# A change to a kernel

A Trainium2 kernel in Tile for eight cores. Each change is traced through the code before it is run; then its result is given, and at the end why.

## The inputs

From the reference program:

~~~python
D_MODEL = 1024
BATCH = 1
SEQ = 512
DEPTH = 1
NSA_HEADS = 8
NSA_KV_GROUPS = 2
NSA_HPG = NSA_HEADS // NSA_KV_GROUPS
NSA_DK = 64
NSA_DV = 64
CMP_LEN = 32
CMP_STRIDE = 16
CMP_HIDDEN = 256
SLC_BLOCK = 64
SLC_TOPK = 16
WINDOW = 512
NSA_QCHUNK = 64
FORCED_SCORE = 1e4
ML_HEADS = 4
ML_DK = 128
ML_DV = 128
ML_CHUNK = 64
CONV_WIDTH = 4
D_FF = 4 * D_MODEL
REL_BUCKETS = 32
REL_MAX_DIST = 128
RMS_EPS = 1e-6
NSA_QW = NSA_HEADS * NSA_DK
NSA_KW = NSA_KV_GROUPS * NSA_DK
NSA_VW = NSA_KV_GROUPS * NSA_DV
NSA_OW = NSA_HEADS * NSA_DV
ML_QW = ML_HEADS * ML_DK
ML_VW = ML_HEADS * ML_DV
PROJ_WIDTHS = (NSA_QW, NSA_KW, NSA_VW, NSA_KW, NSA_VW, NSA_KW, NSA_VW, 3 * NSA_HEADS,
               ML_QW, ML_QW, ML_VW, ML_HEADS, ML_HEADS, ML_VW, 2 * D_MODEL)
D_PROJ = sum(PROJ_WIDTHS)
kernel_name = 'hybrid_nsa_mlstm_block'
_drawn_inputs = setup_float32
def setup_float32(seed: int = 0) -> dict:
    key = jax.random.key(0)
    keys = iter(jax.random.split(key, 40))
    def nrm(shape, scale):
        return jax.random.normal(next(keys), shape, jnp.float32) * scale
    L = DEPTH
    inp = {}
    inp['x'] = nrm((BATCH, SEQ, D_MODEL), 1.0)
    inp['norm1_g'] = 1.0 + nrm((L, D_MODEL), 0.01)
    inp['w_in'] = nrm((L, D_MODEL, D_PROJ), D_MODEL ** -0.5)
    inp['nsa_q_gain'] = 1.0 + nrm((L, NSA_DK), 0.01)
    inp['nsa_k_gain'] = 1.0 + nrm((L, 3, NSA_DK), 0.01)
    for name, d in (('k', NSA_DK), ('v', NSA_DV)):
        inp['cmp_' + name + '_pos'] = nrm((L, CMP_LEN, d), 0.1)
        inp['cmp_' + name + '_w1'] = nrm((L, CMP_LEN * d, CMP_HIDDEN), (CMP_LEN * d) ** -0.5)
        inp['cmp_' + name + '_b1'] = nrm((L, CMP_HIDDEN), 0.01)
        inp['cmp_' + name + '_w2'] = nrm((L, CMP_HIDDEN, d), CMP_HIDDEN ** -0.5)
        inp['cmp_' + name + '_b2'] = nrm((L, d), 0.01)
    inp['rel_table'] = nrm((REL_BUCKETS, NSA_HEADS), 0.5)
    inp['ml_conv_w'] = nrm((L, CONV_WIDTH, 2 * ML_QW), CONV_WIDTH ** -0.5)
    inp['ml_conv_b'] = nrm((L, 2 * ML_QW), 0.01)
    inp['ml_i_bias'] = nrm((L, ML_HEADS), 0.1)
    inp['ml_f_bias'] = jnp.linspace(3.0, 6.0, ML_HEADS, dtype=jnp.float32)[None, :] + nrm((L, ML_HEADS), 0.1)
    inp['w_branch_a'] = nrm((L, NSA_OW, D_MODEL), NSA_OW ** -0.5)
    inp['w_branch_b'] = nrm((L, ML_VW, D_MODEL), ML_VW ** -0.5)
    inp['w_out'] = nrm((L, D_MODEL, D_MODEL), D_MODEL ** -0.5)
    inp['norm2_g'] = 1.0 + nrm((L, D_MODEL), 0.01)
    inp['w_ff1'] = nrm((L, D_MODEL, D_FF), D_MODEL ** -0.5)
    inp['w_ff2'] = nrm((L, D_FF, D_MODEL), D_FF ** -0.5)
    return inp
def setup_float32(seed=0):
    import zlib
    import numpy as np
    out = dict(_drawn_inputs(seed))
    spreads = {}
    factors = {'norm1_g': 8.0,
     'nsa_q_gain': 8.0,
     'nsa_k_gain': 8.0,
     'cmp_k_pos': 8.0,
     'cmp_k_b1': 23.404,
     'cmp_k_b2': 64.0,
     'cmp_v_pos': 10.766,
     'cmp_v_b1': 64.0,
     'cmp_v_b2': 64.0,
     'ml_conv_b': 64.0,
     'ml_i_bias': 25.629,
     'norm2_g': 33.231}
    for name, (base, spread) in spreads.items():
        noise = np.random.default_rng([zlib.crc32(name.encode()), seed]).standard_normal(out[name].shape)
        drawn = base * np.exp(spread * noise) if base else spread * noise
        out[name] = __import__('jax').numpy.asarray(drawn.astype(out[name].dtype))
    for name, factor in factors.items():
        out[name] = (out[name] * factor).astype(out[name].dtype)
    return out
def setup_inputs():
    return {k: jnp.asarray(v).astype(jnp.bfloat16) for k, v in setup_float32(0).items()}
~~~

## The kernel

This version passes the check below. Parts that the changes do not touch are left out, as marked.

~~~python
import math
from contextlib import ExitStack
import ml_dtypes
import numpy as np
import concourse.bass as bass
from concourse import mybir
from concourse.kernels.custom_comms.mesh import (
    tile_mesh_allgather_device,
    tile_mesh_alltoall_device,
    tile_mesh_reducescatter_device,
)
G = [list(range(8))]
BF = mybir.dt.bfloat16
FR = mybir.dt.float32r
F32 = mybir.dt.float32
ALU = mybir.AluOpType
AF = mybir.ActivationFunctionType
AX = mybir.AxisListType
ALL8 = ("core_a", "core_b", "hbm")
NEG = -1e30
def input_shard_spec():
    q4 = ("core_b", "hbm")
# ... lines 23 to 35 left out
def _buckets(n):
    nf = np.maximum(n, 1).astype(np.float32)
    large = 16 + (np.log(nf / 16) / np.float32(math.log(8.0)) * 16).astype(np.int32)
    return np.where(n < 16, n, np.minimum(large, 31))
# ... lines 40 to 52 left out
def kernel(tc, ins, outs):
# ... lines 54 to 58 left out
    W = ins["w_in"][0].rearrange("(k p) f -> p k f", p=128)
    out = outs[0][0]
    V, S, T, Pl = nc.vector, nc.scalar, nc.tensor, nc.gpsimd
    with (
# ... lines 63 to 65 left out
        tc.tile_pool(name="dr", bufs=1, space=bass.MemoryType.DRAM) as dr,
    ):
        NB = {"s": 2, "t": 2, "m": 3, "y": 1}
        def bank(tag):
            return pp.tile([128, 512], F32, tag=tag, name="bk" + tag, bufs=NB[tag])
        def dep(a, b, kind):
            tc.add_manual_dep(a.ins, b.ins.name, mybir.DependencyInfo(kind, mybir.DependencyReason.DATA), reason="order")
        def zero(ap, start):
            return T.matmul(ap, z1[0:1, 0 : ap.shape[0]], z1[0:1, 0 : ap.shape[1]], start=start, stop=not start)
        wz = sb.tile([128, 512], BF, name="wz")
        V.memset(wz[:], 0.0)
        z1 = sb.tile([1, 512], BF, name="z1")
        V.memset(z1[:], 0.0)
        wt = []
        def warm(n):
            for _ in range(4 * n):
                T.matmul(wt[-1][:, 0:128], wz[:, 0:128], wz[:, 0:128], start=True, stop=True)
        bulk = []
        def big(dst, src):
            d = nc.sync.dma_start(out=dst, in_=src)
            if len(bulk) >= 2:
                dep(d, bulk[-2], mybir.DependencyClass.Sync)
            else:
                dep(d, wnd, mybir.DependencyClass.Sync)
            bulk.append(d)
            return d
        why = "partition_id is 0..7"
        def wl(eng, dst, base, dyn, n, pitch=None):
            if pitch is None:
                return eng.dma_start(out=dst, in_=W[:, :, bass.ds(dyn + base, n)])
            else:
                for j in range(2):
                    eng.dma_start(out=dst[:, :, j * n : j * n + n], in_=W[:, :, bass.ds(dyn + (base + j * pitch), n)])
        xT = sb.tile([128, 8, 512], BF, name="xT")
        wqs = sb.tile([128, 8, 192], BF, name="wqs", tag="wqs")
        wc = sb.tile([128, 8, 128], BF, name="wc", tag="wc")
        wn = sb.tile([128, 8, 261], BF, name="wn")
        wif = sb.tile([128, 8, 8], BF, name="wif")
        wqk = sb.tile([128, 8, 256], BF, name="wqk", tag="wqk")
        wmg = sb.tile([128, 8, 256], BF, name="wmg", tag="wmg")
        g1 = sb.tile([128, 8], BF, name="g1")
        cst = sb.tile([128, 5, 128], BF, name="cst")
# ... lines 108 to 110 left out
        S.add_instruction(mybir.InstLoadActFuncSet(name=nc.get_next_instruction_name(), engine=mybir.EngineType.Activation, act_func_set_id=6))
# ... lines 112 to 121 left out
        tab = sb.tile([32, 1], BF, name="tab")
        nc.gpsimd.dma_start(out=tab[:], in_=ins["rel_table"][:, :])
        oh = sb.tile([32, 512], BF, name="oh")
        nc.gpsimd.dma_start(out=oh[:], in_=oh_d[:])
        PM = sb.tile([64, 128], BF, name="PM")
        cbr = sb.tile([128, 2, 128], BF, name="cbr")
# ... lines 128 to 145 left out
        w2c = sb.tile([128, 128], BF, name="w2c")
        V.memset(w2c[:], 0.0)
        b2 = sb.tile([32, 128], BF, name="b2")
        ib = sb.tile([128, 2], BF, name="ib")
# ... lines 150 to 152 left out
        w1c = sb.tile([128, 32, 64], BF, name="w1c", tag="w1c")
# ... lines 154 to 159 left out
        wab = [sb.tile([128, 4, 1024], BF, name=f"wab{h}", tag=f"wab{h}") for h in range(2)]
        wf1 = sb.tile([128, 8, 1024], BF, name="wf1")
        wf2 = sb.tile([128, 8, 1024], BF, name="wf2")
# ... lines 163 to 166 left out
        with tc.manual_schedule(engines={mybir.EngineType.PE}), ExitStack() as head:
            ident, anti, utri, cmask, blk = (cst[:, i, :] for i in range(5))
            ones = sb.tile([128, 128], BF, name="ones")
            V.memset(ones[:], 1.0)
            onr = sb.tile([128, 512], BF, name="onr")
            V.memset(onr[:], 1.0)
            crow = sb.tile([128, 512], BF, name="crow")
            V.memset(crow[:], 0.0)
            id32 = sb.tile([128, 128], F32, name="id32")
            u32 = sb.tile([128, 128], F32, name="u32")
            on32 = sb.tile([128, 128], F32, name="on32")
            V.memset(on32[:], 1.0)
            eps = sb.tile([128, 1], F32, name="eps")
            V.memset(eps[:], 1e-6)
            e64f = sb.tile([128, 128], F32, name="e64f")
            V.memset(e64f[:], 64e-6 / 128)
            e64 = sb.tile([128, 128], FR, name="e64")
            V.tensor_copy(e64[:], e64f[:])
            e1 = sb.tile([1, 2], FR, name="e1")
            V.tensor_copy(e1[:], onr[0:1, 0:2])
            mh = sb.tile([128, 1], F32, name="mh")
            V.memset(mh[:], -0.5)
            def rsqrt(o, i):
                n = i.shape[-1] if len(i.shape) == 2 else None
                m = mh[0 : i.shape[0], 0 : int(np.prod(i.shape[1:]))]
                if len(i.shape) == 3:
                    m = m.rearrange("p (a b) -> p a b", b=i.shape[2])
                Pl.tensor_tensor(out=o, in0=i, in1=m, op=ALU.pow)
            def rel_bias():
                fp = bank("y")
                T.matmul(fp[0:1, :], tab[:, 0:1], oh[:, :], start=True, stop=True)
                return fp
            fv = sb.tile([1, 1024], BF, name="fv")
            V.memset(fv[:, 512:1024], NEG)
            X = sb.tile([128, 896], BF, name="X")
            wt.append(bank("t"))
            blkr = sb.tile([128, 128], FR, name="blkr")
            g1f = sb.tile([128, 8], F32, name="g1f")
            wr = sb.tile([128, 8, 256], FR, name="wr")
            xgs = [sb.tile([128, 4, 512], BF, name=f"xg{h}", tag=f"zT{h}") for h in range(2)]
            xg = lambda k: xgs[k // 4][:, k % 4]
            vb, qp, kp, cp = bank("s"), bank("s"), bank("m"), bank("t")
            xra = sb.tile([128, 8, 512], FR, name="xra", tag="wo")
            fl = lambda k: dict(start=k == 0, stop=k == 7)
            vrow = sb.tile([128, 512], FR, name="vrow")
            def square(p):
                for k in (2 * p, 2 * p + 1):
                    sq = rot.tile([128, 512], BF, name="sq", bufs=3)
                    V.tensor_tensor(out=sq[:], in0=xT[:, k, :], in1=xT[:, k, :], op=ALU.mult)
                    S.activation(xra[:, k], xT[:, k, :], AF.Copy, scale=g1f[:, k : k + 1])
                    T.matmul(vb[:], ones[:], sq[:], **fl(k))
            def gain(p):
                for k in (2 * p, 2 * p + 1):
                    V.tensor_scalar(out=xg(k), in0=xT[:, k, :], scalar1=g1f[:, k : k + 1], scalar2=None, op0=ALU.mult)
            def qproj(p):
                for k in (2 * p, 2 * p + 1):
                    T.matmul(qp[:], wr[:, k, 0:128], xra[:, k], **fl(k))
            def kproj(p):
                for k in (2 * p, 2 * p + 1):
                    T.matmul(kp[:], wr[:, k, 128:256], xra[:, k], **fl(k))
            def cproj(p):
                for k in (2 * p, 2 * p + 1):
                    T.matmul(cp[:], wc[:, k, :], xg(k), **fl(k))
            warm(8)
            with tc.manual_schedule(engines={mybir.EngineType.DVE, mybir.EngineType.Activation, mybir.EngineType.Pool}):
# ... lines 232 to 244 left out
                fd = dr.tile([1, 1024], BF, name="fd")
                nc.gpsimd.dma_start(out=fd[:], in_=fv[:])
                warm(3)
                square(2)
                V.tensor_copy(wr[:, :, 128:256], wqs[:, :, 64:192])
                qproj(2)
                kproj(0)
                kproj(1)
                square(3)
                V.tensor_scalar(out=vrow[:], in0=vb[:], scalar1=1.0 / 1024, scalar2=1e-6, op0=ALU.mult, op1=ALU.add)
                V.tensor_copy(blkr[:], blk)
                kproj(2)
# ... lines 257 to 261 left out
                nc.gpsimd.dma_start(out=w2c[64:128, 64:128], in_=ins["cmp_v_w2"][0])
                nc.gpsimd.dma_start(out=b2[:, 0:64], in_=ins["cmp_k_b2"][0:1, :].broadcast_to([32, 64]))
                nc.gpsimd.dma_start(out=b2[:, 64:128], in_=ins["cmp_v_b2"][0:1, :].broadcast_to([32, 64]))
                fdap = fd[:]
                nc.gpsimd.dma_start(out=X[:], in_=bass.AP(tensor=fdap.tensor, offset=fdap.offset, ap=[[1, 128], [1, 896]]))
                nc.gpsimd.dma_start(out=ib[:, 0:1], in_=ins["ml_i_bias"][0:1, :].broadcast_to([128, 1]))
                last = nc.gpsimd.dma_start(out=ib[:, 1:2], in_=ins["ml_f_bias"][0:1, :].broadcast_to([128, 1]))
                tc.hold_ready_signals(G, last.ins)
            cproj(0)
            cproj(1)
            wo = sb.tile([128, 8, 1024], BF, name="wo", tag="wo")
# ... lines 273 to 279 left out
            with tc.manual_schedule(engines={mybir.EngineType.DVE, mybir.EngineType.Activation}):
                pmp = bank("y")
                T.matmul(pmp[:, 0:64], PM[:, :], ident[0:64, 0:64], start=True, stop=True)
                PT_ = sb.tile([128, 64], F32, name="PT_")
                V.tensor_copy(PT_[:], pmp[:, 0:64])
                g2, gq, gk, b1 = PT_[:, 0:8], PT_[:, 26:27], PT_[:, 27:29], PT_[:, 29:30]
                cw = PT_[:, 16:24].rearrange("p (j t) -> p j t", j=2)
                gv = sb.tile([128, 2], F32, name="gv")
# ... lines 288 to 291 left out
                rc = sb.tile([128, 4], F32, name="rc")
                rb = sb.tile([128, 512], F32, name="rb")
                dw = sb.tile([128, 2, 4, 128], BF, name="dw")
                for j in range(2):
                    for t in range(4):
                        Pl.tensor_scalar(out=dw[:, j, t, :], in0=ident, scalar1=cw[:, j, t : t + 1], scalar2=None, op0=ALU.mult)
                xo = sb.tile([128, 4, 2, 2, 32], BF, name="xo")
                for m in range(8):
# ... lines 300 to 303 left out
                sel = sb.tile([128, 2, 16], BF, name="sel")
                idj = ident.rearrange("p (h j a) -> p j h a", h=2, a=16)
                Pl.tensor_tensor(out=sel[:], in0=idj[:, 0], in1=idj[:, 1], op=ALU.add)
                for j in (2, 3):
                    Pl.tensor_tensor(out=sel[:], in0=sel[:], in1=idj[:, j], op=ALU.add)
                V.tensor_copy(wn[:, :, 259:261], wif[:].rearrange("p k (two h) -> p k two h", two=2)[:, :, :, bass.ds(mlh, 1)].squeeze(3))
                vv = sb.tile([128, 4, 193], BF, name="vv")
                V.memset(vv[:, :, 192:193], 1.0)
                oz = sb.tile([128, 4, 69], F32, name="oz")
                def nat(i):
                    n_ = bank("m")
                    for k in range(8):
                        T.matmul(n_[:, 0:261], xg(k)[:, i * 128 : (i + 1) * 128], wn[:, k, :], start=k == 0, stop=k == 7)
                    return n_
                def nat_out(i, n_):
                    S.activation(vv[:, i, 0:192], n_[:, 0:192], AF.Copy, scale=rc[:, i : i + 1])
                    V.tensor_scalar(out=oz[:, i, :], in0=n_[:, 192:261], scalar1=rc[:, i : i + 1], scalar2=None, op0=ALU.mult)
                sm = sb.tile([128, 4, 2], F32, name="sm")
                mx = sb.tile([128, 4, 2], F32, name="mx")
                cg = sb.tile([128, 4, 2], F32, name="cg")
                Ps = {}
                pts = {}
                def scores(i):
                    nk = 128 * (i + 1)
                    ss = []
                    for b in range(2):
                        rows = slice(b * 64, b * 64 + 64)
                        s_ = bank("s")
                        T.matmul(s_[:, 0:nk], qT[rows, i * 128 : (i + 1) * 128], kT[rows, 0:nk], start=True, stop=False)
                        ss.append(s_)
                    for s_ in ss:
                        T.matmul(s_[:, 0:nk], anti, X[:, 384 - 128 * i : 512], start=False, stop=True)
                    return ss
                def soft(i, ss):
                    nk = 128 * (i + 1)
                    for b in range(2):
                        V.tensor_reduce(out=mx[:, i, b : b + 1], in_=ss[b][:, 0:nk], axis=AX.X, op=ALU.max, negate=True)
                    for b in range(2):
                        p_ = sb.tile([128, nk], BF, name=f"p{b}{i}")
                        S.activation(p_[:], ss[b][:, 0:nk], AF.Exp, bias=mx[:, i, b : b + 1], accum_out=sm[:, i, b : b + 1])
                        Ps[b, i] = p_
                def gains(i):
                    i2 = slice(i, i + 2)
                    V.tensor_scalar(out=cg[:, i2, :], in0=sm[:, i2, :], scalar1=1e-30, scalar2=None, op0=ALU.max)
                    V.reciprocal(cg[:, i2, :], cg[:, i2, :])
                    V.tensor_tensor(out=cg[:, i2, :], in0=cg[:, i2, :], in1=gt[:, i2, 1:3], op=ALU.mult)
                def diag(i):
                    dg = rot.tile([128, 2, 128], BF, name="dg")
                    for b in range(2):
                        V.tensor_scalar(out=dg[:, b, :], in0=ident, scalar1=cg[:, i, b : b + 1], scalar2=None, op0=ALU.mult)
                    return dg
                def turn(i, dg):
                    nk = 128 * (i + 1)
                    for b in range(2):
                        t_ps = bank("t")
                        for kb in range(i + 1):
                            T.matmul(t_ps[:, kb * 128 : (kb + 1) * 128], Ps[b, i][:, kb * 128 : (kb + 1) * 128], dg[:, b, :], start=True, stop=True)
                        pt = rot.tile([128, 512], BF, name="pt", tag=f"pt{b}")
                        S.copy(pt[:, 0:nk], t_ps[:, 0:nk])
                        pts[b, i] = pt
                def busy(n):
                    for _ in range(n):
                        T.matmul(ya[0:64, :], wz[:, 0:64], wz[:], start=False, stop=False)
                def values(i):
                    for b in range(2):
                        for kb in range(i + 1):
                            T.matmul(
                                ya[0:64, i * 128 : (i + 1) * 128], vv[:, kb, b * 64 : b * 64 + 64], pts[b, i][:, kb * 128 : (kb + 1) * 128],
                                start=False, stop=False,
                            )
                def projT(w, b_=None, ks=range(8)):
                    b_ = b_ or bank("m")
                    for k in ks:
                        T.matmul(b_[:], w[:, k, :], xg(k), start=k == 0, stop=k == 7)
                    return b_
                def shift(j, mp):
                    xs = sb.tile([128, 515], BF, name=f"xs{j}")
                    Pl.memset(xs[:, 0:3], 0.0)
                    V.tensor_tensor(out=xs[:, 3:515], in0=mp[:], in1=rb[:], op=ALU.mult)
                    return xs
                def conv(j, xs):
                    cv = bank("m")
                    T.matmul(cv[:], cbr[:, j, :], onr[:], start=True, stop=False)
                    for t in range(4):
                        T.matmul(cv[:], dw[:, j, t, :], xs[:, t : t + 512], start=False, stop=t == 3)
                    tz = rot.tile([128, 512], F32, name="tz", tag="f", bufs=4)
                    S.activation(tz[:], cv[:], AF.Tanh, scale=0.5)
                    return cv, tz
                def silu(j, cv, tz):
                    o_ = sb.tile([128, 512], BF, name=f"mqk{j}")
                    V.scalar_tensor_tensor(out=o_[:], in0=tz[:], scalar=1.0, in1=cv[:], op0=ALU.add, op1=ALU.mult)
                    return o_
                GTs = [sb.tile([128, 8, 64], BF, name=f"GT{j}") for j in range(2)]
                byq = lambda ap: ap.rearrange("p (q s a) -> p q s a", s=8, a=16)
                bys = lambda ap: ap.rearrange("p (s q a) -> p q s a", s=8, a=16)
                def gate(j, gp):
                    gz = rot.tile([128, 512], F32, name="gz", tag="f", bufs=4)
                    dst = bys(GTs[j][:].rearrange("p s t -> p (s t)"))
                    for h in range(2) if j else ():
                        hs = slice(h * 256, h * 256 + 256)
                        qs = slice(h * 2, h * 2 + 2)
                        V.tensor_tensor(out=gz[:, hs], in0=gp[:, hs], in1=rb[:, hs], op=ALU.mult)
                        l = S.activation(dst[:, qs], byq(gz[:])[:, qs], AF.Tanh, scale=0.5)
                    if not j:
                        V.tensor_tensor(out=gz[:], in0=gp[:], in1=rb[:], op=ALU.mult)
                        S.activation(gz[:], gz[:], AF.Tanh, scale=0.5)
                        l = Pl.tensor_scalar(out=dst, in0=byq(gz[:]), scalar1=0.5, scalar2=0.5, op0=ALU.mult, op1=ALU.add)
                    share(1 + j, GTs[j][:], rearrange="R P S F -> S P R F")
                    return l
                qT = sb.tile([128, 512], FR, name="qT")
                kT = sb.tile([128, 512], FR, name="kT")
                sqrs = []
                for ps_ in (qp, kp):
                    sqr = rot.tile([128, 512], FR, name="sqr")
                    S.activation(sqr[:], ps_[:], AF.Square)
                    sqrs.append(sqr)
                S.activation(rc[:], rcp[:, 0:8:2], AF.Ln)
                S.activation(rc[:], rc[:], AF.Exp, scale=-0.5)
                S.activation(rb[:], vb[:], AF.Ln, scale=1.0 / 1024, bias=eps[:, 0:1])
                ns = {}
                def qk_norm(j):
                    ps_, dst = ((qp, qT), (kp, kT))[j]
                    sp = bank("yt"[j])
                    T.matmul(sp[:], e64[:], vrow[:], start=True, stop=False)
                    T.matmul(sp[:], blkr[:], sqrs[j][:], start=False, stop=True)
                    rs = rot.tile([128, 512], F32, name="rs", tag="f", bufs=4)
                    S.activation(rs[:], sp[:], AF.Ln, scale=1.0 / 64)
                    S.activation(rs[:], rs[:], AF.Exp, scale=-0.5)
                    if j == 0:
                        V.tensor_tensor(out=dst[:], in0=ps_[:], in1=rs[:], op=ALU.mult)
                    else:
                        V.scalar_tensor_tensor(out=dst[:], in0=ps_[:], scalar=gv[:, 0:1], in1=rs[:], op0=ALU.mult, op1=ALU.mult)
                cproj(2)
                qk_norm(0)
# ... lines 438 to 443 left out
                KZ = sb.tile([128, 16, 34], BF, name="KZ")
# ... lines 445 to 457 left out
                li = sb.tile([128, 4], F32, name="li")
                fr = sb.tile([128, 4], F32, name="fr")
                V.tensor_scalar(out=fr[:], in0=zz[:, :, 4], scalar1=ib[:, 1:2], scalar2=None, op0=ALU.add)
                fa = sb.tile([128, 4], F32, name="fa")
                V.scalar_tensor_tensor(out=fa[:], in0=fr[:], scalar=-1.0, in1=fr[:], op0=ALU.mult, op1=ALU.min)
                S.activation(fa[:], fa[:], AF.Exp)
                gt = sb.tile([128, 4, 3], F32, name="gt")
                V.tensor_scalar(out=gt[:], in0=zz[:, :, 0:3], scalar1=-1.0, scalar2=85.0, op0=ALU.mult, op1=ALU.min)
                S.activation(fa[:], fa[:], AF.Ln, bias=1.0)
                S.activation(gt[:], gt[:], AF.Exp)
                V.tensor_scalar(out=li[:], in0=zz[:, :, 3], scalar1=ib[:, 0:1], scalar2=None, op0=ALU.add)
                hh = bank("t")
                zero(hh[0:64, 0:33], True)
                zero(hh[64:128, 0:33], True)
                for l in range(32):
                    o_ = l // 16
                    src = slice(2 * o_, 2 * o_ + 32)
                    T.matmul(hh[0:64, o_ : o_ + 32], w1c[0:64, l, :], KZ[0:64, l % 16, src], start=False, stop=l == 31)
                    T.matmul(hh[64:128, o_ : o_ + 32], w1c[64:128, l, :], KZ[64:128, l % 16, src], start=False, stop=l == 31)
                ss = scores(1)
                mp = projT(wqk[:, :, 0:128])
                soft(1, ss)
                lf = sb.tile([128, 4], F32, name="lf")
                V.scalar_tensor_tensor(out=lf[:], in0=fr[:], scalar=0.0, in1=fa[:], op0=ALU.min, op1=ALU.subtract)
                V.tensor_copy(u32[:], utri)
                lp = sb.tile([128, 4], F32, name="lp")
                Pl.memset(lp[:, 0:1], 0.0)
                V.tensor_tensor_scan(out=lp[:, 1:4], data0=on32[:, 0:3], data1=lf[:, 0:3], initial=0.0, op0=ALU.mult, op1=ALU.add)
                b1p = sb.tile([128, 1], F32, name="b1p")
                hh_ = sb.tile([128, 31], F32, name="hh_")
                V.tensor_reduce(out=b1p[:], in_=hh[:, 0:33:32], axis=AX.X, op=ALU.add)
                V.tensor_scalar(out=gt[:], in0=gt[:], scalar1=1.0, scalar2=None, op0=ALU.add)
                V.tensor_scalar(out=hh_[:], in0=hh[:, 1:32], scalar1=b1p[:], scalar2=b1, op0=ALU.add, op1=ALU.add)
                V.reciprocal(gt[:], gt[:])
                h2_ = sb.tile([128, 31], F32, name="h2_")
                V.tensor_tensor(out=h2_[:], in0=hh_[:], in1=hh_[:], op=ALU.mult)
                V.tensor_scalar(out=h2_[:], in0=h2_[:], scalar1=0.044715, scalar2=1.0, op0=ALU.mult, op1=ALU.add)
                V.tensor_tensor(out=h2_[:], in0=h2_[:], in1=hh_[:], op=ALU.mult)
                c2 = 2.0 * math.sqrt(2.0 / math.pi)
                V.tensor_scalar(out=h2_[:], in0=h2_[:], scalar1=-c2, scalar2=85.0, op0=ALU.mult, op1=ALU.min)
                th = sb.tile([128, 31], F32, name="th")
# ... lines 499 to 506 left out
                so = sb.tile([128, 4, 64], F32, name="so")
                S.activation(so[:], oz[:, :, 0:64], AF.Tanh, scale=0.5)
                Pl.tensor_scalar(out=so[:], in0=so[:], scalar1=0.5, scalar2=0.5, op0=ALU.mult, op1=ALU.add)
                mp = projT(wqk[:, :, 128:256])
                turn(0, dg)
                V.tensor_scalar(out=th[:], in0=th[:], scalar1=1.0, scalar2=None, op0=ALU.add)
                V.reciprocal(th[:], th[:])
                gel = sb.tile([128, 31], BF, name="gel")
                V.tensor_tensor(out=gel[:], in0=th[:], in1=hh_[:], op=ALU.mult)
                Bc = sb.tile([128, 4], F32, name="Bc")
                V.tensor_copy(Bc[:], bp[:, 0:4])
                aj = sb.tile([128, 4], F32, name="aj")
                V.tensor_tensor(out=aj[:], in0=li[:], in1=bp[:, 0:4], op=ALU.subtract)
                ajb = sb.tile([128, 4], BF, name="ajb")
                V.tensor_copy(ajb[:], aj[:])
                ss = scores(2)
                xs1 = shift(1, mp)
                ar = bank("m")
                for i in range(4):
                    T.matmul(ar[0:1, i * 128 : (i + 1) * 128], ajb[:, i : i + 1], ident, start=True, stop=True)
                pk = bank("t")
                T.matmul(pk[0:31, 0:128], gel[:], w2c[:], start=True, stop=True)
                soft(2, ss)
                cz0 = conv(0, xs0)
                turn(1, dg1)
                kvp = sb.tile([32, 128], F32, name="kvp")
                Pl.memset(kvp[:], 0.0)
                V.scalar_tensor_tensor(out=kvp[0:31, :], in0=b2[0:31, :], scalar=0.25, in1=pk[0:31, 0:128], op0=ALU.mult, op1=ALU.add)
                kvr = sb.tile([32, 8, 128], F32, name="kvr")
                GRs = [sb.tile([128, 8, 64], BF, name=f"GR{j}") for j in range(2)]
                YR = sb.tile([128, 8, 64], BF, name="YR")
                XG = [sb.tile([128, 8, 128], BF, name=f"XG{h}") for h in range(2)]
                msr = sb.tile([128, 4, 1], F32, name="msr")
                dests = [t[:] for t in (kvr, *GRs, YR, *XG, msr)]
                c1 = head.enter_context(tc.collective(replica_groups=G, shared_outs=dests, sems=len(dests)))
                def share(k, src, **how):
                    n = c1.remote_dma_broadcast_einops(dests[k], src, remote_sem=c1.sems[k], **how)
                    c1.wait_inc(c1.sems[k], n, acquire=[dests[k]])
                share(0, kvp[:], repeat="R P F -> S P R F")
                ss = scores(3)
                V.tensor_tensor_scan(out=crow[0:1, :], data0=ar[0:1, :], data1=z1[:], initial=0.0, op0=ALU.max, op1=ALU.max)
                mq = silu(0, *cz0)
                soft(3, ss)
                cz1 = conv(1, xs1)
                ya = bank("y")
                zero(ya[0:64, :], True)
                values(0)
                cB, cM = bank("s"), bank("s")
                T.matmul(cB[:], ones[:], crow[:], start=True, stop=True)
                T.matmul(cM[:], ones[:], crow[:], start=True, stop=False)
                T.matmul(cM[:], ident, cmask.unsqueeze(1).broadcast_to([128, 4, 128]), start=False, stop=True)
                D = sb.tile([128, 4, 512], BF, name="D")
                kvc = sb.tile([32, 128], F32, name="kvc")
                V.tensor_reduce(
                    out=kvc[:], in_=kvr[:, bass.ds(grp * 4, 4), :].rearrange("p s c -> p c s"), axis=AX.X, op=ALU.add
                )
                vcm = sb.tile([32, 64], BF, name="vcm")
                Pl.tensor_copy(vcm[:], kvc[:, 64:128])
                kss = sb.tile([32, 1], F32, name="kss")
                ksq = sb.tile([32, 64], F32, name="ksq")
                V.tensor_tensor(out=ksq[:], in0=kvc[:, 0:64], in1=kvc[:, 0:64], op=ALU.mult)
                V.tensor_reduce(out=kss[:], in_=ksq[:], axis=AX.X, op=ALU.add)
                V.tensor_scalar(out=kss[:], in0=kss[:], scalar1=1.0 / 64, scalar2=1e-6, op0=ALU.mult, op1=ALU.add)
                krs = sb.tile([32, 1], F32, name="krs")
                rsqrt(krs[:], kss[:])
# ... lines 572 to 578 left out
                dg3 = diag(3)
                V.tensor_copy(id32[:], ident)
                kcn = sb.tile([32, 64], F32, name="kcn")
                V.tensor_scalar(out=kcn[:], in0=kvc[:, 0:64], scalar1=krs[:, 0:1], scalar2=None, op0=ALU.mult)
# ... lines 583 to 585 left out
                Wt = sb.tile([128, 4, 512], BF, name="Wt")
                st = {}
                def wt_mm(j):
                    st[j] = bank("m")
                    T.matmul(st[j][:, j * 128 :], mk[:, j * 128 : (j + 1) * 128], mq[:, j * 128 :], start=True, stop=True)
                def wt_(j):
                    V.scalar_tensor_tensor(
                        out=Wt[:, j, j * 128 :], in0=st[j][:, j * 128 :], scalar=0.25 * 128.0**-0.5, in1=D[:, j, j * 128 :], op0=ALU.mult, op1=ALU.mult
                    )
# ... lines 595 to 601 left out
                kcT = sb.tile([64, 32], FR, name="kcT")
# ... lines 603 to 609 left out
                for i in range(4):
                    T.matmul(cC[:, i : i + 1], crow[0:1, i * 128 : (i + 1) * 128], ones[0:1, 0:1], start=True, stop=True)
                em = sb.tile([128, 4], F32, name="em")
                V.tensor_tensor(out=em[:], in0=Bc[:], in1=cC[:, 0:4], op=ALU.add)
                sc = bank("s")
                scv = sc[:, 0:128].rearrange("p (a b) -> p a b", b=32)
# ... lines 616 to 625 left out
                mxc = sb.tile([128, 4], F32, name="mxc")
                nd = sb.tile([128, 4], F32, name="nd")
                Sc = sb.tile([128, 4, 31], F32, name="Sc")
                Pc = sb.tile([128, 4, 31], BF, name="Pc")
                cc_ = sb.tile([128, 4], F32, name="cc_")
                Pg = sb.tile([128, 4, 31], BF, name="Pg")
                yb = sb.tile([128, 4, 64], BF, name="yb")
                def ymul(i):
                    V.scalar_tensor_tensor(out=yb[:, i, :], in0=nmv[:, i, 0:64], scalar=nd[:, i : i + 1], in1=so[:, i, :], op0=ALU.mult, op1=ALU.mult)
                V.tensor_scalar(out=em[:], in0=em[:], scalar1=-80.0, scalar2=None, op0=ALU.max)
                S.activation(em[:], em[:], AF.Exp, scale=-1.0)
                V.tensor_reduce(out=mxc[:], in_=scv[:, :, 0:31], axis=AX.X, op=ALU.max)
                V.tensor_scalar(out=mxc[:], in0=mxc[:], scalar1=-1e29, scalar2=None, op0=ALU.max)
                V.tensor_tensor(out=Sc[:], in0=scv[:, :, 0:31], in1=mxc[:].unsqueeze(2).broadcast_to([128, 4, 31]), op=ALU.subtract)
                S.activation(Pc[:], Sc[:], AF.Exp)
                V.scalar_tensor_tensor(out=nd[:], in0=nmv[:, :, 64], scalar=-1.0, in1=em[:], op0=ALU.mult, op1=ALU.max)
                V.tensor_tensor(out=nd[:], in0=nmv[:, :, 64], in1=nd[:], op=ALU.max)
                V.tensor_reduce(out=cc_[:], in_=Pc[:], axis=AX.X, op=ALU.add)
                V.reciprocal(nd[:], nd[:])
                V.tensor_scalar(out=cc_[:], in0=cc_[:], scalar1=1e-30, scalar2=None, op0=ALU.max)
# ... lines 646 to 649 left out
                ymul(2)
                V.tensor_tensor(out=Pg[:], in0=Pc[:], in1=cc_[:].unsqueeze(2).broadcast_to([128, 4, 31]), op=ALU.mult)
                ymul(3)
                turn(3, dg3)
# ... lines 654 to 657 left out
                for i in range(4):
                    T.matmul(c_ps[0:31, i * 128 : (i + 1) * 128], Pg[:, i, :], ident, start=True, stop=True)
                yt = bank("m")
                for i in range(4):
                    T.matmul(yt[64:128, i * 128 : (i + 1) * 128], yb[:, i, :], ident, start=True, stop=True)
                ptc = sb.tile([32, 512], BF, name="ptc")
                S.copy(ptc[0:31, :], c_ps[0:31, :])
                projT(wmg[:, :, 128:256], gp, range(4, 6))
                T.matmul(ya[0:64, :], vcm[0:31, :], ptc[0:31, :], start=False, stop=True)
                projT(wmg[:, :, 128:256], gp, range(6, 8))
                Y = sb.tile([128, 512], BF, name="Y")
                for k in range(2):
                    V.tensor_scalar(out=wf1[:, k, :], in0=wf1[:, k, :], scalar1=g2[:, k : k + 1], scalar2=None, op0=ALU.mult)
                V.tensor_scalar(out=bys(Y[64:128, :]), in0=byq(yt[64:128, :]), scalar1=0.5, scalar2=None, op0=ALU.mult)
                S.copy(bys(Y[0:64, :]), byq(ya[0:64, :]))
                for k in range(2, 4):
                    V.tensor_scalar(out=wf1[:, k, :], in0=wf1[:, k, :], scalar1=g2[:, k : k + 1], scalar2=None, op0=ALU.mult)
                share(3, Y[:].rearrange("p (s t) -> p s t", t=64), rearrange="R P S F -> S P R F")
                gl = gate(1, gp)
                for h in range(2):
# ... lines 678 to 680 left out
            with tc.manual_schedule(engines={mybir.EngineType.DVE, mybir.EngineType.Activation, mybir.EngineType.SP}), ExitStack() as tail:
                pab = [(bank("s"), bank("s"))]
                wt.append(bank("m"))
                warm(3)
                xos = [bank(t) for t in "ttmm"]
                for q in range(4):
                    T.matmul(xos[q][:, 0:128], ident, xo[:, q].rearrange("p h m e -> p (h m e)"), start=True, stop=False)
                mx_ = sb.tile([128, 8, 64], BF, name="mx_")
                m1 = rot.tile([128, 8, 64], F32, name="m1", tag="f", bufs=4)
                m2 = rot.tile([128, 8, 64], F32, name="m2", tag="f", bufs=4)
                parts = (range(0, 2), range(2, 5), range(5, 8))
                pab.append((bank("y"), bank("m")))
                pab.append((bank("s"), bank("s")))
                for part, (pa, pb) in zip(parts, pab):
                    for m in part:
                        for r in range(8):
                            for o_, q_ in ((pa, slice(0, 64)), (pb, slice(64, 128))):
                                T.matmul(o_[:, m * 64 : (m + 1) * 64], wab[r // 4][q_, r % 4, m * 128 : (m + 1) * 128], YR[q_, r, :], start=r == 0, stop=r == 7)
                    ms = slice(part[0], part[-1] + 1)
                    cs = slice(part[0] * 64, (part[-1] + 1) * 64)
                    V.tensor_tensor(out=m1[:, ms], in0=pa[:, cs].rearrange("p (m t) -> p m t", t=64), in1=GRs[0][:, ms], op=ALU.mult)
                    V.scalar_tensor_tensor(
                        out=m2[:, ms], in0=GRs[1][:, ms], scalar=1.0, in1=pb[:, cs].rearrange("p (m t) -> p m t", t=64), op0=ALU.add, op1=ALU.mult
                    )
                    V.tensor_tensor(out=mx_[:, ms], in0=m1[:, ms], in1=m2[:, ms], op=ALU.add)
                st_ = (None, "b")
                XS = []
                for part in parts:
                    for mm in range(8):
                        for k in part:
                            T.matmul(
                                xos[mm // 2][:, 0:128].rearrange("p (h m e) -> p m h e", h=2, m=2)[:, mm % 2], wo[:, k, mm * 128 : (mm + 1) * 128], mx_[:, k, :],
                                start=False, stop=mm % 2 == 1 and k == 7,
                            )
                for h in range(2):
                    XSh = sb.tile([128, 8, 128], BF, name=f"XS{h}", tag=("wqs", "wc")[h])
                    for n in range(2):
                        src = xos[2 * h + n][:, 0:128].rearrange("p (h c) -> p h c", h=2)
                        dst = XSh[:, :, n * 64 : n * 64 + 64].rearrange("p (h r) c -> p h r c", h=2)
                        (S.copy if n else V.tensor_copy)(dst, src.unsqueeze(2).broadcast_to([128, 2, 4, 64]))
                    share(4 + h, XSh[:], rearrange="R P S F -> S P R F")
                    XS.append(XSh)
                wt.append(bank("s"))
                warm(2)
                x1q = sb.tile([128, 8, 2, 32], BF, name="x1q")
                x1n = sb.tile([128, 8, 2, 2, 16], BF, name="x1n")
                msp = bank("y")
                xt = bank("t")
                msb = sb.tile([64, 1], F32, name="msb")
                x1t = sb.tile([128, 512], BF, name="x1t")
                def resid(dst, m, b, **kw):
                    T.matmul(
                        dst[(m // 2) * 32 : (m // 2) * 32 + 32, b * 256 + (m % 2) * 128 : b * 256 + (m % 2) * 128 + 128],
                        x1n[:, m, b].rearrange("p h a -> p (h a)"), ident, **kw,
                    )
                def own(h):
                    ms = slice(h * 4, h * 4 + 4)
                    xv = XS[h][:, 0:8:4, :].rearrange("p h (m e) -> p h m e", e=32)
                    l = S.activation(x1q[:, ms].rearrange("p m h e -> p h m e"), xv, AF.Square)
                    for b in range(2):
                        V.tensor_copy(x1n[:, ms, b].rearrange("p m h a -> p h m a"), xv[:, :, :, b * 16 : b * 16 + 16])
                    for m in range(4):
                        for b in range(2):
                            resid(xt, h * 4 + m, b, start=True, stop=True)
                    return l
                aT = sb.tile([128, 8, 256], BF, name="aT")
                fbs = [bank("s"), bank("s"), bank("m"), bank("m")]
                fps = [fbs[f // 2][:, (f % 2) * 256 : (f % 2) * 256 + 256] for f in range(8)]
                def ff1(k, f):
                    T.matmul(
                        fps[f], wf1[:, k, f * 128 : (f + 1) * 128],
                        XG[k // 4][:].rearrange("p r (m b a) -> p m b r a", b=2, a=16)[:, k % 4],
                        start=k == 0 and f % 2 == 0, stop=k == 7 and f % 2 == 1,
                    )
                own(0)
                lo = own(1)
                for h in range(2, 4):
                    dep(big(wf2[:, h * 2 : h * 2 + 2], wf2v[:, h * 2 : h * 2 + 2]), lo, mybir.DependencyClass.Sync)
                for m in range(8):
                    T.matmul(msp[0:64, 0:2], x1q[:, m].rearrange("p h e -> p (h e)"), ones[:, 0:2], start=m == 0, stop=m == 7)
                V.tensor_scalar(out=msb[:], in0=msp[0:64, 0:1], scalar1=1.0 / 1024, scalar2=1e-6, op0=ALU.mult, op1=ALU.add)
                share(6, msb[:], repeat="R (q a) c -> S (R a) q c", sizes=dict(a=16))
                head.close()
                S.copy(x1t[:], xt[:])
                for k in range(4):
                    for f in range(8):
                        ff1(k, f)
                for g in range(4):
                    for f in (2 * g, 2 * g + 1):
                        for k in range(4, 8):
                            ff1(k, f)
                    zr = rot.tile([128, 512], F32, name="zr", tag="f", bufs=4)
                    S.activation(zr[:], fbs[g][:], AF.Relu)
                    V.tensor_tensor(out=aT[:, 2 * g : 2 * g + 2, :].rearrange("p f t -> p (f t)"), in0=zr[:], in1=zr[:], op=ALU.mult)
                r2 = sb.tile([128, 2], F32, name="r2")
                V.reciprocal(r2[:], msr[:, bass.ds(half2, 2), 0])
                outv = out.rearrange("(h b p) (g c) -> b p h g c", b=2, p=128, c=256)
                ots = []
                zss = [sb.tile([128, w], BF, name=f"zs{k}", **({"tag": t} if t else {})) for k, (w, t) in enumerate(((512, "wqk"), (512, "w1c"), (512, "wmg"), (256, "wqs"), (256, None)))]
                OGs = [sb.tile([128, w, 256], BF, name=f"OG{k}", **({"tag": t} if t else {})) for k, (w, t) in enumerate(((4, "wab0"), (4, "wab1"), (4, "wo"), (2, "wc"), (2, None)))]
                cc = tail.enter_context(tc.collective(replica_groups=G, shared_outs=[t[:] for t in zss + OGs], sems=10))
                def send(on, k, b, g0, g1):
                    n = cc.remote_dma_broadcast_einops(OGs[k][:], on, remote_sem=cc.sems[5 + k], repeat="R (q a) c -> S (R a) q c", sizes=dict(a=16))
                    cc.wait_inc(cc.sems[5 + k], n, acquire=[OGs[k][:]])
                    if g1 - g0 == 1:
                        return [(outv[b, :, :, g0], OGs[k][:])]
                    return [(outv[b, :, h, g0:g1], OGs[k][:, h::2, :]) for h in range(2)]
                def scaled(eng, zN, zb, b, c0, w):
                    zh = zN[:, c0 : c0 + w]
                    if eng is V:
                        V.tensor_scalar(out=zh, in0=zb[:, 0:w], scalar1=r2[:, b : b + 1], scalar2=None, op0=ALU.mult)
                    else:
                        return S.activation(zh, zb[:, 0:w], AF.Copy, scale=r2[:, b : b + 1])
                def ff2(zb, b, c0, w, fs):
                    for f in fs:
                        T.matmul(zb[:, 0:w], aT[:, f, b * 128 : (b + 1) * 128], wf2[:, f, c0 : c0 + w], start=f == 0, stop=f == 7)
                def exchange(zN, k):
                    n = cc.remote_dma_broadcast_einops(zss[k][:], zN, remote_sem=cc.sems[k], rearrange="R (S a) c -> S (R a) c", sizes=dict(a=16))
                    cc.wait_inc(cc.sems[k], n, acquire=[zss[k][:]])
                def total(o_, zs, **kw):
                    T.matmul(o_, sel[:].rearrange("p h a -> p (h a)"), zs, **kw)
                zN = [sb.tile([128, 1024], BF, name=f"zN{b}", tag=f"zT{b}") for b in range(2)]
                pieces = ((0, 0, 2), (0, 2, 4), (1, 0, 2), (1, 2, 3), (1, 3, 4))
                on = [sb.tile([128, 256], BF, name=f"on{b}") for b in range(2)]
                ot = [bank("s"), None]
                jobs = []
                def add_up(k):
                    b, g0, g1 = pieces[k]
                    for g in range(g0, g1):
                        total(ot[b][g * 32 : g * 32 + 32, 0:256], zss[k][:, (g - g0) * 256 : (g - g0 + 1) * 256], start=True, stop=True)
                def finish(k):
                    b, g0, g1 = pieces[k]
                    rows = slice(g0 * 32, g1 * 32)
                    l = V.tensor_tensor(out=on[b][rows, :], in0=ot[b][rows, 0:256], in1=x1t[rows, b * 256 : b * 256 + 256], op=ALU.add)
                    jobs.append(send(on[b][rows, :], k, b, g0, g1))
                    return l
                za, zc = bank("t"), bank("t")
                ff2(za, 0, 0, 512, range(6))
# ... lines 819 to 855 left out
~~~

## The check

Each version is built for the chip and then run in the instruction-level simulator with its race detector on. The run must end, and the outputs must be finite and agree with the reference within bounds. A version can fail by a data race, a semaphore race, a deadlock, NaN or inf, wrong values, a read of memory that it has not written, or a refusal by the build. The simulator fills memory that was never written with NaN and refuses most reads of bytes that still belong to an earlier tile. Tile gives a tile its slot at its first write; tiles of one tag take their slots in the order in which the code first writes them, while other ready work may be reordered; a deadlock over slots is found when the kernel is built. The race detector takes semaphore waits and drains, with what follows from them, as order. Queue order serves between TensorE's matmuls and transposes, except in the row-tile case below; on another engine it does not order a compute instruction's write after an earlier compute instruction's read, whatever the distance. It also counts as data races, when nothing orders them, two engines on one PSUM bank and 32-partition quadrant, reads included; two matmuls from different row tiles of one tiling mode into one bank and quadrant; and two Pool instructions in which different Q7 cores both read or both write the same 16 partitions, the cores being counted from each operand's start partition. A wait on an engine's compute instruction covers its earlier compute instructions. Most reads of SBUF or PSUM bytes last written under another tensor's name are refused, padding included.

## Change 1, to the kernel above

~~~diff
--- before.py
+++ after.py
@@ -535,7 +535,7 @@
                 kvr = sb.tile([32, 8, 128], F32, name="kvr")
                 GRs = [sb.tile([128, 8, 64], BF, name=f"GR{j}") for j in range(2)]
                 YR = sb.tile([128, 8, 64], BF, name="YR")
-                XG = [sb.tile([128, 8, 128], BF, name=f"XG{h}") for h in range(2)]
+                XG = [sb.tile([128, 8, 64], BF, name=f"XG{n}") for n in range(4)]
                 msr = sb.tile([128, 4, 1], F32, name="msr")
                 dests = [t[:] for t in (kvr, *GRs, YR, *XG, msr)]
                 c1 = head.enter_context(tc.collective(replica_groups=G, shared_outs=dests, sems=len(dests)))
@@ -712,57 +712,55 @@
                                 xos[mm // 2][:, 0:128].rearrange("p (h m e) -> p m h e", h=2, m=2)[:, mm % 2], wo[:, k, mm * 128 : (mm + 1) * 128], mx_[:, k, :],
                                 start=False, stop=mm % 2 == 1 and k == 7,
                             )
-                for h in range(2):
-                    XSh = sb.tile([128, 8, 128], BF, name=f"XS{h}", tag=("wqs", "wc")[h])
-                    for n in range(2):
-                        src = xos[2 * h + n][:, 0:128].rearrange("p (h c) -> p h c", h=2)
-                        dst = XSh[:, :, n * 64 : n * 64 + 64].rearrange("p (h r) c -> p h r c", h=2)
-                        (S.copy if n else V.tensor_copy)(dst, src.unsqueeze(2).broadcast_to([128, 2, 4, 64]))
-                    share(4 + h, XSh[:], rearrange="R P S F -> S P R F")
-                    XS.append(XSh)
+                for n in range(4):
+                    if n % 2 == 0:
+                        XSp = sb.tile([128, 2, 8, 64], BF, name=f"XS{n}", tag=("wqs", "wc")[n // 2])
+                    XSn = XSp[:, n % 2]
+                    src = xos[n][:, 0:128].rearrange("p (h c) -> p h c", h=2)
+                    dst = XSn.rearrange("p (h r) c -> p h r c", h=2)
+                    (V.tensor_copy if n % 2 else S.copy)(dst, src.unsqueeze(2).broadcast_to([128, 2, 4, 64]))
+                    share(4 + n, XSn, rearrange="R P S F -> S P R F")
+                    XS.append(XSn)
                 wt.append(bank("s"))
-                warm(2)
+                warm(4)
                 x1q = sb.tile([128, 8, 2, 32], BF, name="x1q")
-                x1n = sb.tile([128, 8, 2, 2, 16], BF, name="x1n")
+                x1s = sb.tile([128, 64], BF, name="x1s")
+                x1n = sb.tile([128, 4, 4, 2, 16], BF, name="x1n")
                 msp = bank("y")
                 xt = bank("t")
                 msb = sb.tile([64, 1], F32, name="msb")
                 x1t = sb.tile([128, 512], BF, name="x1t")
-                def resid(dst, m, b, **kw):
-                    T.matmul(
-                        dst[(m // 2) * 32 : (m // 2) * 32 + 32, b * 256 + (m % 2) * 128 : b * 256 + (m % 2) * 128 + 128],
-                        x1n[:, m, b].rearrange("p h a -> p (h a)"), ident, **kw,
-                    )
-                def own(h):
-                    ms = slice(h * 4, h * 4 + 4)
-                    xv = XS[h][:, 0:8:4, :].rearrange("p h (m e) -> p h m e", e=32)
-                    l = S.activation(x1q[:, ms].rearrange("p m h e -> p h m e"), xv, AF.Square)
-                    for b in range(2):
-                        V.tensor_copy(x1n[:, ms, b].rearrange("p m h a -> p h m a"), xv[:, :, :, b * 16 : b * 16 + 16])
-                    for m in range(4):
-                        for b in range(2):
-                            resid(xt, h * 4 + m, b, start=True, stop=True)
-                    return l
+                for n in range(4):
+                    xv = XS[n][:, 0:8:4, :]
+                    lo = S.activation(x1q[:, 2 * n : 2 * n + 2].rearrange("p m h e -> p h m e"), xv.rearrange("p h (m e) -> p h m e", e=32), AF.Square)
+                    V.tensor_copy(x1n[:, :, n].rearrange("p k h a -> p h k a"), xv.rearrange("p h (k a) -> p h k a", a=16))
+                with nc.allow_low_precision("partial sums that the PE adds up in fp32"):
+                    V.tensor_reduce(out=x1s[:], in_=x1q[:].rearrange("p m h e -> p (h e) m"), axis=AX.X, op=ALU.add)
                 aT = sb.tile([128, 8, 256], BF, name="aT")
                 fbs = [bank("s"), bank("s"), bank("m"), bank("m")]
                 fps = [fbs[f // 2][:, (f % 2) * 256 : (f % 2) * 256 + 256] for f in range(8)]
                 def ff1(k, f):
                     T.matmul(
                         fps[f], wf1[:, k, f * 128 : (f + 1) * 128],
-                        XG[k // 4][:].rearrange("p r (m b a) -> p m b r a", b=2, a=16)[:, k % 4],
+                        XG[k // 2][:].rearrange("p r (m b a) -> p m b r a", b=2, a=16)[:, k % 2],
                         start=k == 0 and f % 2 == 0, stop=k == 7 and f % 2 == 1,
                     )
-                own(0)
-                lo = own(1)
                 for h in range(2, 4):
                     dep(big(wf2[:, h * 2 : h * 2 + 2], wf2v[:, h * 2 : h * 2 + 2]), lo, mybir.DependencyClass.Sync)
-                for m in range(8):
-                    T.matmul(msp[0:64, 0:2], x1q[:, m].rearrange("p h e -> p (h e)"), ones[:, 0:2], start=m == 0, stop=m == 7)
+                for k in range(2):
+                    for f in range(8):
+                        ff1(k, f)
+                for k in range(4):
+                    T.matmul(
+                        xt[:, (k % 2) * 256 + (k // 2) * 128 : (k % 2) * 256 + (k // 2) * 128 + 128],
+                        x1n[:, k].rearrange("p g h a -> p (g h a)"), ident, start=True, stop=True,
+                    )
+                S.copy(x1t[:], xt[:])
+                T.matmul(msp[0:64, 0:2], x1s[:], ones[:, 0:2], start=True, stop=True)
                 V.tensor_scalar(out=msb[:], in0=msp[0:64, 0:1], scalar1=1.0 / 1024, scalar2=1e-6, op0=ALU.mult, op1=ALU.add)
-                share(6, msb[:], repeat="R (q a) c -> S (R a) q c", sizes=dict(a=16))
+                share(8, msb[:], repeat="R (q a) c -> S (R a) q c", sizes=dict(a=16))
                 head.close()
-                S.copy(x1t[:], xt[:])
-                for k in range(4):
+                for k in range(2, 4):
                     for f in range(8):
                         ff1(k, f)
                 for g in range(4):
~~~

### Trace

1. The hunks in order.
 - `XG` goes from two tiles [128,8,128] to four [128,8,64]. `dests` grows from 7 to 9 entries, and `c1` takes 9 semaphores.
 - The `XS` loop runs over n = 0..3. It allocates `XSp` [128,2,8,64] at n = 0 (tag "wqs") and n = 2 (tag "wc"), swaps which engine copies which bank, and calls `share(4 + n, ...)`.
 - `warm(2)` becomes `warm(4)`.
 - `x1s` [128,64] is new, and `x1n` becomes [128,4,4,2,16]. `own` and `resid` go, replaced by a loop over n plus a `V.tensor_reduce` into `x1s`.
 - `ff1` indexes `XG[k // 2]` and `k % 2`.
 - On the PE, ff1 for k = 0, 1 comes first, then four transposing matmuls into `xt`, then one `msp` matmul. `S.copy(x1t)` moves ahead of `msp`.
 - `share(6)` becomes `share(8)`, and ff1 continues over `range(2, 4)`.

2. Index map of `dests`. It is kvr 0, GR0 1, GR1 2, YR 3, XG0..XG3 4..7, msr 8. The calls are `share(0)`, `share(1 + j)` with j = 0, 1, `share(3)`, `share(4 + n)` for 4..7, and `share(8, msb[:], ...)`. Each index is used once, with one semaphore `c1.sems[k]` and one `wait_inc` on it. No semaphore carries two transfers. `msr` is still the target of the repeat pattern, so nothing lands in an XG tile by a stale index.

3. Shapes of the shares. `XSp[:, n % 2]` is [128,8,64], 1024 bytes per partition, contiguous. With "R P S F -> S P R F", P=128, S=8 and F=64, so `XG[n]` receives [128, R=8, 64]. That is the shape `share(1 + j, GTs[j][:], ...)` already moves into `GRs`. `XSp` holds 2·8·64·2 = 2048 bytes; the tag "wqs" slot holds 8·192·2 = 3072 and "wc" 8·128·2 = 2048. Both fit.

4. Who fills `XSn`? `xos[n]` has columns `(h m e)` with h=2, m=2, e=32, for output blocks 2n and 2n+1. `src` is [128,2,64], broadcast to [128,2,4,64]; `dst` is `XSn` as (h r) c with r=4. All 8·64 elements are written, the column c being m·32+e. At n = 0 and 2 ScalarE copies, at n = 1 and 3 VectorE. Could two engines meet in one PSUM bank? The four `xos` are four banks (t, t, m, m), each read by one engine. The two halves of `XSp` are disjoint bytes, so the send of half 0 and VectorE's write of half 1 do not overlap.

5. `ff1` operand. `XG[k // 2]` is [128,8,64], and "p r (m b a) -> p m b r a" with b=2, a=16 gives m=2. For k=0: XG[0], m=0. For k=3: XG[1], m=1. For k=7: XG[3], m=1. Block k = 2n + m matches step 4. The slice is [128,2,8,16], N = 256, the width of `fps[f]`. The trips are k = 0,1 early, then 2,3, then 4..7 per g: every k once for every f.

6. Accumulation flags. At k=0 f=0 has start=True and clears its bank; f=1 has start=False, finds the bits clear and overwrites. The Trainium skill on PSUM gives this as a sound idiom for disjoint columns. Do the `xt` and `msp` matmuls put between k=1 and k=2 clear those bits? They are in banks t and y; `fbs` are s, s, m, m. A clear covers only the bank of its own output, so the sums survive.

7. `x1q`. For each n, `x1q[:, 2n:2n+2]` viewed as p h m e is [128,2,2,32]. The input `XS[n][:, 0:8:4, :]` takes rows 0 and 4 (h = 0, 1, r = 0) and is viewed as [128,2,2,32] too. Four trips fill blocks 0..7, so the reduce has every byte before it.

8. `V.tensor_reduce` on "p m h e -> p (h e) m": h stride 32, e stride 1, so (h e) merges to 64 elements of step 1, with m of step 64 innermost, 8 long. The output is `x1s` [128,64]. Is a bf16 result refused? It stands inside `nc.allow_low_precision(...)`. Each sum is rounded once, about 2^-9 relative, and 128 partitions are then added in fp32, so the mean square changes far less than its bf16 inputs already vary. `msp[0:64, 0:2]` = x1s.T @ ones, with rows h·32+e as before; the sum over eight m matmuls became a sum before one matmul.

9. `x1n` and `xt`, the easiest place for a permutation. Formerly block m, half b went to rows (m//2)·32 + h·16 + a and columns b·256 + (m%2)·128 + p. Now c = m'·32 + b·16 + a is split as (k a) with a=16, so k = 2m' + b. `x1n[:, :, n]` is [128,4,2,16], rearranged to p h k a [128,2,4,16], equal to the input's [128,2,4,16]. The matmul takes `x1n[:, k]` as (g h a), 128 columns, so row = g·32 + h·16 + a with g = n = m//2. The column base is (k%2)·256 + (k//2)·128 = b·256 + m'·128. Trial: m=5, b=1 gives n=2, m'=1, k=3: rows from 64, columns 384..511; formerly rows 64, columns 256+128 = 384. Equal. The four k cover columns 0, 256, 128, 384, so `xt` is full before `S.copy(x1t[:], xt[:])`.

10. Does `start=True` on each of the four clear earlier results? Only bits are cleared, not data, and none of them accumulates afterwards. K is 128 throughout, so there are no row tiles.

11. Slots. `xt` is the third "t" tile after `xos[0]` and `xos[1]`; it takes a slot freed by a copy out. `fbs` take s, s, m, m: the s slots come from the last `pab` pair and the `warm` tile, which ends before ff1; the m slots from finished `xos`/`pab` tiles. `msp` is y, after the second `pab` pair's y tile. Those copies need only PE work that precedes `warm(4)`.

12. Can PE order now make a cycle? The PE waits in ff1 for `XG[0]` before producing `xt` and `msp`. `XG[0]` needs `share(4)` from all cores, which needs only the earlier `xos` matmuls and `S.copy`. ScalarE runs its copies and squares, then `S.copy(x1t)`; VectorE runs its copies, `x1n`, reduce, then `msb`. None of the four XG shares depends on `xt`, `msp` or `share(8)`. The wf2 DMAs wait on `lo`, the n=3 square, which also needs no PE work after `xos`. No cycle closes.

13. Remaining. `XSp` is read by sends, squares and `x1n` copies before `zss[3]` and `OGs[3]` take the same tags, as tracked accesses. `x1s` adds 128 bytes; the XG total stays 4096 and `x1n` 1024. `warm(4)` only writes its own s bank. Lines 819 to 855 are left out; a use of `own` or `resid` there cannot be seen.

14. Forecast. No fault was found. The riskiest new access is the early ff1 read of `XG[0]` ahead of `share(8)` and `head.close()`; it is closed by `c1.wait_inc(c1.sems[k], n, acquire=[dests[k]])` with k=4, whose sends need nothing from later PE work. The version is expected to pass.

Verdict before the run: it passes the check (chance of passing: 87 in 100).

### Result

The version passed the check.

## Why change 1 passed

A near version was refused by the build:

~~~text
ValueError: Not enough space for pool "rot" with 20 kb per partition, max_allocated=0 in MemoryType.SB. There was 16.75 kb per partition left
Pool allocated at kernel.py:76
~~~

From that version to this one:

~~~diff
--- before.py
+++ after.py
@@ -714,9 +714,11 @@
                             )
                 for n in range(4):
-                    XSn = sb.tile([128, 8, 64], BF, name=f"XS{n}")
+                    if n % 2 == 0:
+                        XSp = sb.tile([128, 2, 8, 64], BF, name=f"XS{n}", tag=("wqs", "wc")[n // 2])
+                    XSn = XSp[:, n % 2]
                     src = xos[n][:, 0:128].rearrange("p (h c) -> p h c", h=2)
-                    dst = XSn[:].rearrange("p (h r) c -> p h r c", h=2)
+                    dst = XSn.rearrange("p (h r) c -> p h r c", h=2)
                     (V.tensor_copy if n % 2 else S.copy)(dst, src.unsqueeze(2).broadcast_to([128, 2, 4, 64]))
-                    share(4 + n, XSn[:], rearrange="R P S F -> S P R F")
+                    share(4 + n, XSn, rearrange="R P S F -> S P R F")
                     XS.append(XSn)
                 wt.append(bank("s"))
~~~

The narrow place is SBUF space. Four separate `XS{n}` tiles need a home, and the change keeps them in memory that already exists: `XSp` [128, 2, 8, 64] in bf16 is 2·8·64·2 = 2048 bytes per partition. Two of them take the tags "wqs" (8·192·2 = 3072 bytes) and "wc" (8·128·2 = 2048 bytes), the same tags the old `XSh` used. Tiles of one tag share slots sized to the largest, so they add nothing.

The near version wrote `XSn = sb.tile([128, 8, 64], BF, name=f"XS{n}")` without a tag. Each name then took its own slot, four times 1024 bytes, 4 KiB in all. Its message says that pool "rot" needs 20 kb and 16.75 kb were left: 3.25 short. Without the 4 KiB, 20.75 would be left, 0.75 over (derived from the message and the differing lines; the full sum is not printed).

The rest of the change costs little: `XG` stays 4096 bytes, `x1n` stays 1024, and `x1s` adds 128.

Correctness rests on index maps: `XG[k // 2]` with `k % 2` matches blocks 2n and 2n+1, and the new `xt` columns put block m=5, b=1 at row 64, column 384, as before. The rule on space comes from the message; the tag sharing comes from the code.

On a chip. No chip run of this version is shown, and a pass in the simulator leaves that open.

The trace in hindsight. The forecast was right. Steps 5 and 9 decided the values and step 3 the slots; The trace did not see that space was the tight point: step 3 checked that each `XSp` fits its slot and step 13 that growth is small, but neither said that tag reuse saves 4 KiB, and step 14 named the early ff1 read as riskiest. The result settles that read and the slot order in step 11 for the simulator. Step 2 leans on the call of `gate` for j = 0, which is not printed, and step 13 on left-out lines 819 to 855.

To carry over. When a change splits a staging tile into several, check whether each new name reuses an existing tag whose slot is large enough; an untagged name opens a new slot and can leave a later pool without room.
